# A change to a kernel

A Trainium2 kernel in Tile. Each change is traced through the code before it is run; then its result is given, and at the end why.

## The inputs

From the reference program:

~~~python
D_MODEL = 1024
BATCH = 1
SEQ = 512
DEPTH = 2
DEC_BATCH = 1
DEC_SEQ = 256
PAST_LEN = 128
HEAD_DIM = 64
A_WIDTH = D_MODEL // 2
A_HEADS = A_WIDTH // HEAD_DIM
B_WIDTH = D_MODEL - A_WIDTH
IN_AB = 3 * A_WIDTH + 3 * B_WIDTH
DILATED_BRANCHES = ((128, 1), (512, 4), (2048, 16))
CONV_WIDTH = 3
ROPE_THETA = 500000.0
ROPE_DIM = HEAD_DIM // 4
RWKV_HEAD = 64
RWKV_HEADS = D_MODEL // RWKV_HEAD
DECAY_LORA = 64
AAA_LORA = 64
GATE_LORA = 128
GN_EPS = 64e-5
N_MEM = 256
CA_HEADS = 4
CA_HEAD_DIM = D_MODEL // CA_HEADS
FF_RAW = -(-8 * D_MODEL // 3)
D_FF = -(-FF_RAW // 256) * 256
N_EVEN = (DEPTH + 1) // 2
N_ODD = DEPTH // 2
RMS_EPS = 1e-6
NEG_INF = -1e30
kernel_name = 'hybrid_dilated_conv_rwkv7_encoder'
~~~

The reference program's inputs, by name, type and shape:

~~~text
x_prompt: float32 [1, 512, 1024]
x_sample: float32 [1, 256, 1024]
mem_prompt: float32 [1, 256, 1024]
mem_sample: float32 [1, 256, 1024]
norm_mix: float32 [2, 1024]
norm_cross: float32 [2, 1024]
norm_mem: float32 [2, 1024]
norm_ffn: float32 [2, 1024]
norm_final: float32 [1024]
ab_w_in: float32 [1, 1024, 3072]
ab_w_out: float32 [1, 1024, 1024]
ab_conv: float32 [1, 3, 512]
rw_mu: float32 [1, 6, 1024]
rw_wr: float32 [1, 1024, 1024]
rw_wk: float32 [1, 1024, 1024]
rw_wv: float32 [1, 1024, 1024]
rw_wo: float32 [1, 1024, 1024]
rw_w0: float32 [1, 2, 1024]
rw_w1: float32 [1, 2, 1024, 64]
rw_w2: float32 [1, 2, 64, 1024]
rw_a0: float32 [1, 2, 1024]
rw_a1: float32 [1, 2, 1024, 64]
rw_a2: float32 [1, 2, 64, 1024]
rw_g1: float32 [1, 1024, 128]
rw_g2: float32 [1, 128, 1024]
rw_kk: float32 [1, 1024]
rw_ka: float32 [1, 1024]
rw_rk: float32 [1, 16, 64]
rw_lnx_w: float32 [1, 1024]
rw_lnx_b: float32 [1, 1024]
ca_wq: float32 [2, 1024, 1024]
ca_wkv: float32 [2, 1024, 2048]
ca_wo: float32 [2, 1024, 1024]
ffn_wgu: float32 [2, 1024, 5632]
ffn_wdown: float32 [2, 2816, 1024]
~~~

## The kernel

This version passes the check below. Parts that the changes do not touch are left out, as marked.

~~~python
from contextlib import ExitStack, contextmanager
import concourse.bass as bass
import concourse.tile as tile
from concourse import mybir
from concourse.masks import make_identity
F32 = mybir.dt.float32
F32R = mybir.dt.float32r
I32 = mybir.dt.int32
AF = mybir.ActivationFunctionType
OP = mybir.AluOpType
AX = mybir.AxisListType
PSUM = bass.MemoryType.PSUM
D = 1024
KT = 8
SP, SS = 512, 256
T = SP + SS
SEQS = ((0, SP), (SP, T))
NMEM = 256
DFF = 2816
RMS_EPS = 1e-6
class Net:
    def __init__(self, ctx, tc, a, xs=None):
        self.ctx, self.tc, self.nc, self.a = ctx, tc, tc.nc, a
        nc = self.nc
        pool = lambda name, bufs=1, **kw: ctx.enter_context(tc.tile_pool(name=name, bufs=bufs, **kw))
        self.cst = pool("cst")
        self.tp = pool("tp", 2)
        self.open_x()
        with self.dense():
            self.consts()
    def big(self, name):
        pool, n = self.bigs
        return pool.tile([128, 12 * 65], F32, name=name, tag="t", bufs=n)[:, :T]
    def open_x(self):
        self.res = self.tc.tile_pool(name="res", bufs=1, side="right")
        pool = self.res.__enter__()
        self.x = [pool.tile([128, T], F32, name=f"x{m}") for m in range(KT)]
    def close_x(self):
        self.res.__exit__(None, None, None)
        self.x = None
    @contextmanager
    def dense(self):
        with ExitStack() as c:
            pool = lambda name, bufs=1, **kw: c.enter_context(self.tc.tile_pool(name=name, bufs=bufs, reuse_waits="tile", **kw))
            self.wp = pool("wp", 2)
            self.xsp = pool("xsp")
            self.nrm = pool("nrm")
            self.bigs = pool("bigs"), 6
            self.pmm = pool("pmm", 3, space=PSUM)
            self.psm = pool("psm", 2, space=PSUM)
            yield
    @contextmanager
    def phase(self, name="ph"):
        with self.tc.tile_pool(name=name, bufs=1, reuse_waits="tile") as p:
            old, self.ph = getattr(self, "ph", None), p
            yield p
            self.ph = old
    def consts(self):
        nc, a = self.nc, self.a
        self.ident = self.cst.tile([128, 128], F32, name="ident")
        make_identity(nc, self.ident)
        self.ones = self.cst.tile([128, 128], F32, name="ones")
        nc.vector.memset(self.ones, 1.0)
        rows, self.col = [], {}
# ... lines 65 to 76 left out
        self.par = self.cst.tile([128, n_rows], F32, name="par")
        for t0 in range(0, n_rows, 128):
            n = min(128, n_rows - t0)
            stage = self.tp.tile([128, 128], F32, name="pstage", bufs=1)
# ... lines 81 to 90 left out
            ps = self.psm.tile([128, 128], F32, name="sm")
            nc.tensor.transpose(ps[:, :n], stage[:n, :], self.ident[:n, :n])
            nc.vector.tensor_copy(self.par[:, t0:t0 + n], ps[:, :n])
    def p(self, name, i, m):
        c = self.col[name] + i * 8 + m
        return self.par[:, c:c + 1]
    def load_x(self, srcs):
        nc = self.nc
        for src, (s0, s1) in zip(srcs, SEQS):
            for t0 in range(s0, s1, 128):
                st = self.ph.tile([128, D], F32, name="xstage", bufs=3)
                nc.sync.dma_start(st, src[t0 - s0:t0 - s0 + 128, :])
                for h in range(2):
                    ps = self.psm.tile([128, 4, 128], F32, name="sm")
                    for i in range(4):
                        nc.tensor.transpose(ps[:, i, :], st[:, (4 * h + i) * 128:(4 * h + i + 1) * 128], self.ident)
                    for i in range(4):
                        nc.any.tensor_copy(self.x[4 * h + i][:, t0:t0 + 128], ps[:, i, :])
    def rsqrt(self, v, n, eps, scale):
        nc = self.nc
        w = self.tp.tile([128, 16], F32, name="rs_w")
        nc.vector.tensor_scalar(w[:, :n], v, scale, eps, op0=OP.mult, op1=OP.add)
        return self.rsqrt_of(w, n)
    def rsqrt_of(self, w, n):
        nc = self.nc
        y = self.tp.tile([128, 16], F32, name="rs_y")
        t = self.tp.tile([128, 16], F32, name="rs_t")
        b = self.tp.tile([128, 16], I32, name="rs_b")
        nc.vector.tensor_single_scalar(b[:, :n], w[:, :n].bitcast(I32), 1, op=OP.arith_shift_right)
        nc.vector.tensor_scalar(y[:, :n].bitcast(I32), b[:, :n], -1.0, float(0x5f3759df), op0=OP.mult, op1=OP.add)
        for _ in range(4):
            nc.vector.tensor_mul(t[:, :n], y[:, :n], y[:, :n])
            nc.vector.scalar_tensor_tensor(t[:, :n], t[:, :n], -0.5, w[:, :n], op0=OP.mult, op1=OP.mult)
            nc.vector.scalar_tensor_tensor(y[:, :n], t[:, :n], 1.5, y[:, :n], op0=OP.add, op1=OP.mult)
        return y
    def spread(self, y, n):
        nc = self.nc
        bc = self.big("bc").rearrange("p (t c) -> p t c", t=6)
        nc.vector.tensor_copy(bc[:, :n], y[:, :n].unsqueeze(2).to_broadcast([128, n, 128]))
        ps = self.pmm.tile([128, T], F32, name="mm")
        for t in range(n):
            nc.tensor.transpose(ps[:, t * 128:(t + 1) * 128], bc[:, t, :], self.ident)
        r = self.nrm.tile([128, T], F32, name="rstd", bufs=2)
        nc.scalar.copy(r[:, :n * 128], ps[:, :n * 128])
        return r
    def rstd(self, acc, n=6):
        nc = self.nc
        ps = self.psm.tile([128, 8], F32, name="sm")
        for t in range(n):
            nc.tensor.matmul(ps[:, t:t + 1], lhsT=acc[:, t * 128:(t + 1) * 128], rhs=self.ones[:, 0:1],
                             start=True, stop=True)
        return self.spread(self.rsqrt(ps[:, :n], n, RMS_EPS, 1.0 / D), n)
    def split(self, src, g=None, n=T, tag="xs", bufs=16):
        nc = self.nc
        pool = self.xsp if tag == "xs" else self.ph
        hi = pool.tile([128, T], F32R, name=tag, bufs=bufs)
        lo = pool.tile([128, T], F32R, name=tag, bufs=bufs)
        if g is None:
            nc.scalar.copy(hi[:, :n], src)
            nc.vector.tensor_sub(lo[:, :n], src, hi[:, :n].bitcast(F32))
        else:
            nc.scalar.activation(hi[:, :n], src, AF.Copy, scale=g)
            nc.vector.scalar_tensor_tensor(lo[:, :n], src, g, hi[:, :n].bitcast(F32), op0=OP.mult, op1=OP.subtract)
        return hi[:, :n], lo[:, :n]
    def norm_in(self, name, l):
        nc = self.nc
        out, acc = [], None
        for m in range(KT):
            out.append(self.split(self.x[m], self.p(name, l, m)))
            sq = self.big("sq")
            if acc is None:
                acc = self.nrm.tile([128, T], F32, name="acc", bufs=1)
# ... lines 163 to 167 left out
    def wcols(self, w, r0, nk, c0, n):
        nc = self.nc
        W = min(n, 2048 // nk // 128 * 128)
        cw = min(W, 1024 // nk // 128 * 128)
        for g0 in range(c0, c0 + n, W):
            g = min(W, c0 + n - g0)
            raw = self.wp.tile([128, nk, W], F32, name="wraw", bufs=2)
            nc.sync.dma_start(raw[:, :, :g], w[r0:r0 + nk * 128, g0:g0 + g].rearrange("(k p) c -> p k c", p=128))
            yield from self.wsplit(raw, nk, g, cw)
    def wsplit(self, raw, nk, g, cw):
        nc = self.nc
        for j in range(0, g, cw):
            m = min(cw, g - j)
            hi = self.wp.tile([128, nk, cw], F32R, name="whi", bufs=3)
            lo = self.wp.tile([128, nk, cw], F32R, name="wlo", bufs=3)
            nc.scalar.copy(hi[:, :, :m], raw[:, :, j:j + m])
            nc.vector.tensor_sub(lo[:, :, :m], raw[:, :, j:j + m], hi[:, :, :m].bitcast(F32))
            for i in range(0, m, 128):
                yield hi[:, :, i:i + 128], lo[:, :, i:i + 128]
    def mm(self, ps, w, xs, start=True, stop=True, seqs=SEQS):
        nc = self.nc
        hi, lo = w
        n = len(xs)
        for k in range(n):
            xh, xl = xs[k]
            wh, wl = hi[:, k, :], lo[:, k, :]
            for s0, s1 in seqs:
                nc.tensor.matmul(ps[:, s0:s1], lhsT=wh, rhs=xh[:, s0:s1], start=start and k == 0, stop=False)
                nc.tensor.matmul(ps[:, s0:s1], lhsT=wh, rhs=xl[:, s0:s1], start=False, stop=False)
                nc.tensor.matmul(ps[:, s0:s1], lhsT=wl, rhs=xh[:, s0:s1], start=False, stop=stop and k == n - 1)
    def ffn(self, l):
# ... lines 199 to 201 left out
        for h0, h1 in ((0, 8), (8, 16), (16, 22)):
            hid = []
            for j in range(h0, h1, 2):
                wg = self.wcols(gu, 0, 8, j * 128, 256)
                wu = self.wcols(gu, 0, 8, DFF + j * 128, 256)
                for i in range(2):
                    pg = self.pmm.tile([128, T], F32, name="mm")
# ... lines 209 to 213 left out
                    pu = self.pmm.tile([128, T], F32, name="mm")
# ... lines 215 to 220 left out
            for m, w in enumerate(self.wcols(dn, h0 * 128, h1 - h0, 0, D)):
                ps = self.pmm.tile([128, T], F32, name="mm")
                self.mm(ps, w, hid)
                nc.vector.tensor_add(self.x[m], self.x[m], ps)
    def mem_kv(self, l):
        nc, a = self.nc, self.a
        ss = self.tp.tile([128, 4], F32, name="mss")
        st = []
        for t in range(4):
            st.append(self.mst.tile([128, D], F32, name="mst", bufs=4))
            nc.sync.dma_start(st[t], a[("mem_prompt", "mem_sample")[t // 2]][(t % 2) * 128:(t % 2) * 128 + 128, :])
            sq = self.mst.tile([128, D], F32, name="msq", bufs=1)
# ... lines 233 to 237 left out
        for m in range(KT):
            ps = self.psm.tile([128, 512], F32, name="sm")
# ... lines 240 to 242 left out
        K = self.kv.tile([128, KT, 512], F32, name="K")
        V = self.kv.tile([128, 4, D], F32, name="V")
        for m, w in enumerate(self.wcols(a["ca_wkv"][l], 0, 8, 0, 2 * D)):
            ps = self.pmm.tile([128, T], F32, name="mm")
# ... lines 247 to 253 left out
            p2 = self.psm.tile([128, 4, 128], F32, name="sm")
# ... lines 255 to 258 left out
    def ca(self, l, kv):
        nc, a = self.nc, self.a
        K, V = kv
        xs, rstd = self.norm_in("norm_cross", l)
        wq = self.wcols(a["ca_wq"][l], 0, 8, 0, D)
        for h in range(4):
            q = []
            for i in range(2):
                ps = self.pmm.tile([128, T], F32, name="mm")
                self.mm(ps, next(wq), xs)
                q.append(self.ph.tile([128, T], F32, name="q", bufs=3))
                nc.vector.tensor_mul(q[i], ps, rstd)
            pT = self.ph.tile([128, 2, T], F32, name="pT", bufs=1)
            for t2 in range(3):
                s = t2 // 2
                ps = self.psm.tile([128, 2, NMEM], F32, name="sm")
# ... lines 275 to 279 left out
                mx = self.tp.tile([128, 2], F32, name="mx")
                nc.vector.reduce_max(mx, ps, axis=AX.X, negate=True)
                nc.vector.tensor_scalar_mul(mx, mx, 1.0 / 16)
                p = self.ph.tile([128, 2, NMEM], F32, name="p", bufs=2)
                den = self.tp.tile([128, 2], F32, name="den")
# ... lines 285 to 290 left out
                p2 = self.psm.tile([128, 2, 2, 128], F32, name="sm")
# ... lines 292 to 296 left out
            for c in range(2):
                ps = self.pmm.tile([128, T], F32, name="mm")
# ... lines 299 to 303 left out
            for m, w in enumerate(self.wcols(a["ca_wo"][l], h * 256, 2, 0, D)):
                ps = self.pmm.tile([128, T], F32, name="mm")
                self.mm(ps, w, o)
                nc.vector.tensor_add(self.x[m], self.x[m], ps)
    def mixer0_tables(self, pool):
        nc, a = self.nc, self.a
        BF = mybir.dt.bfloat16
        NS = 896
        self.rot = [pool.tile([128, T], F32, name=f"rot{i}") for i in range(2)]
# ... lines 313 to 315 left out
        self.cnt = pool.tile([128, NS], BF, name="cnt")
        self.mask = pool.tile([128, NS], BF, name="mask")
        ph = self.ph
        d = ph.tile([128, NS], I32, name="d")
        b = ph.tile([128, NS], I32, name="b")
        df = ph.tile([128, NS], F32, name="df")
        f = ph.tile([128, NS], F32, name="f")
        g = ph.tile([128, NS], F32, name="g2")
# ... lines 324 to 339 left out
    def mixer0(self):
# ... lines 341 to 345 left out
        def proj(col, scale=1.0, tag="t", bufs=6):
            ps = self.pmm.tile([128, T], F32, name="mm")
            self.mm(ps, next(self.wcols(w_in, 0, 8, col, 128)), xs)
            z = self.big("z") if tag == "t" else self.ph.tile([128, T], F32, name="z", tag=tag, bufs=bufs)
            nc.vector.scalar_tensor_tensor(z, ps, scale, rstd, op0=OP.mult, op1=OP.mult)
            return z
        def rotary(z):
            r = self.big("r")
            nc.vector.stream_shuffle(r, z, shuf)
            nc.vector.tensor_mul(r, r, rot[1])
            nc.gpsimd.tensor_mul(z, z, rot[0])
            nc.vector.tensor_add(z, z, r)
            return z
        for p in range(4):
# ... lines 360 to 362 left out
            V = self.ph.tile([128, 6, 128], F32, name="V0", bufs=2)
            for h in range(2):
                ps = self.psm.tile([128, 3, 128], F32, name="sm")
# ... lines 366 to 368 left out
            py = self.pmm.tile([128, T], F32, name="mm")
            for h in range(2):
                hs = slice(64 * h, 64 * h + 64)
                pts = [self.ph.tile([128, 4, 512], F32, name="pT0", bufs=1), self.ph.tile([128, 2, 256], F32, name="pT1", bufs=1)]
                for s, (s0, s1) in enumerate(SEQS):
                    n = s1 - s0
                    pT = pts[s]
                    for t in range(n // 128):
                        off = 384 - 128 * t
                        ps = self.psm.tile([128, 512], F32, name="sm")
                        nc.tensor.matmul(ps[:, :n], lhsT=q[hs, s0 + t * 128:s0 + t * 128 + 128], rhs=k[hs, s0:s1],
                                         start=True, stop=True)
                        e = self.ph.tile([128, 512], F32, name="e", bufs=3)
                        mx = self.tp.tile([128, 1], F32, name="mx0")
# ... lines 383 to 385 left out
                        den = self.tp.tile([128, 1], F32, name="den0")
# ... lines 387 to 390 left out
                        p2 = self.psm.tile([128, 4, 128], F32, name="sm")
# ... lines 392 to 400 left out
            U = self.ph.tile([128, T + 4], F32, name="U")
# ... lines 402 to 416 left out
            for m in range(KT):
                ps = self.pmm.tile([128, T], F32, name="mm")
# ... lines 419 to 421 left out
    def cw(self, j, p):
        c = self.col["ab_conv"] + 4 * j + p
        return self.par[:, c:c + 1]
    def mixer1_tables(self, c):
        nc = self.nc
        v = c.tile([128, 128], F32, name="cmp")
        nc.gpsimd.iota(v, pattern=[[1, 128]], base=0, channel_multiplier=-1, allow_small_or_imprecise_dtypes=True)
        self.tri = c.tile([128, 2, 128], F32, name="tri")
# ... lines 430 to 436 left out
        self.blk = c.tile([128, 128], F32, name="blk")
# ... lines 438 to 440 left out
        self.fold = c.tile([128, 64], F32, name="fold")
# ... lines 442 to 444 left out
        self.head0 = c.tile([128, 12, 64], mybir.dt.bfloat16, name="head0")
# ... lines 446 to 448 left out
        self.ka = c.tile([128, 2, 8], F32, name="ka2")
        nc.vector.tensor_scalar(self.ka[:, 0, :], self.par[:, k0:k0 + 8], 0.5, None, op0=OP.mult)
        nc.vector.tensor_scalar(self.ka[:, 1, :], self.par[:, k0:k0 + 8], -0.5, 1.0, op0=OP.mult, op1=OP.add)
        self.half = c.tile([128, 4, 8], F32, name="half")
# ... lines 453 to 456 left out
    def mixer1_proj(self, dram, lora):
# ... lines 458 to 460 left out
        for m in range(KT):
            sq = self.big("sq")
            xsave.append(dram.tile([128, T], F32, name=f"xsave{m}"))
            nc.sync.dma_start(xsave[m], self.x[m])
            if acc is None:
                acc = self.nrm.tile([128, T], F32, name="acc", bufs=1)
# ... lines 467 to 472 left out
        for m in range(KT):
            z = self.ph.tile([128, T + 4], F32, name=f"xn{m}")
# ... lines 475 to 485 left out
        def mixed(i):
            out = []
            for m in range(KT):
                t = self.big("xi")
                for j, (s0, s1) in enumerate(SEQS):
                    o = 1 + 2 * j
                    nc.vector.scalar_tensor_tensor(t[:, s0:s1], self.x[m][:, s0:s1], self.p("rw_mu", i, m),
                                                   xn[m][:, s0 + o:s1 + o], op0=OP.mult, op1=OP.add)
                out.append(self.split(t))
            return out
        def first(w, i):
            raw = self.wp.tile([128, KT, 128], F32, name="wraw", bufs=2)
            if len(w.shape) == 3:
                for d in range(2):
                    nc.sync.dma_start(raw[:, :, 64 * d:64 * d + 64], w[d].rearrange("(k p) c -> p k c", p=128))
            else:
                nc.sync.dma_start(raw, w.rearrange("(k p) c -> p k c", p=128))
            ps = self.pmm.tile([128, T], F32, name="mm")
            self.mm(ps, next(self.wsplit(raw, KT, 128, 128)), mixed(i))
            return ps
        L = [lora.tile([128, T], F32, name=f"l{n}") for n in "wag"]
        nc.scalar.activation(L[2], first(a["rw_g1"][0], 5), AF.Tanh, scale=0.5)
        nc.vector.tensor_scalar(L[2], L[2], 0.5, 0.5, op0=OP.mult, op1=OP.add)
# ... lines 509 to 511 left out
        for n, i, w in (("v", 3, "rw_wv"), ("k", 2, "rw_wk"), ("r", 0, "rw_wr")):
            xs = mixed(i)
            for m, wc in enumerate(self.wcols(a[w][0], 0, 8, 0, D)):
                ps = self.pmm.tile([128, T], F32, name="mm")
# ... lines 516 to 518 left out
                rkv[n, m] = dram.tile([128, T], F32, name=f"{n}{m}")
                nc.sync.dma_start(rkv[n, m], t)
        return xsave, L, rkv
    def head_rsqrt(self, sq, eps, scale, clamp=None):
        nc = self.nc
        ps = self.psm.tile([128, 6, 2], F32, name="sm")
        for t in range(6):
            nc.tensor.matmul(ps[:, t, :], lhsT=sq[:, t * 128:(t + 1) * 128], rhs=self.blk[:, 0:128:64],
                             start=True, stop=True)
        w = self.tp.tile([128, 16], F32, name="rs_w")
        f = ps.rearrange("p t h -> p (t h)")
        if clamp is None:
            nc.vector.tensor_scalar(w[:, :12], f, scale, eps, op0=OP.mult, op1=OP.add)
        else:
            nc.vector.tensor_scalar(w[:, :12], f, clamp, None, op0=OP.max)
        y = self.rsqrt_of(w, 12)
        bc = self.big("bc2").rearrange("p (t h c) -> p t h c", t=6, h=2)
        nc.vector.tensor_copy(bc, y[:, :12].rearrange("p (t h) -> p t h", h=2).unsqueeze(3).to_broadcast([128, 6, 2, 64]))
        out = self.pmm.tile([128, T], F32, name="mm")
        for t in range(6):
            nc.tensor.transpose(out[:, t * 128:(t + 1) * 128], bc[:, t].rearrange("p h c -> p (h c)"), self.ident)
        return out
    def mixer1_scan(self, L, rkv, zs):
        nc, a, ph = self.nc, self.a, self.ph
        KAPPA = 0.6065306597126334
        NC_ = 12
        self.bigs = ph, 8
        t6 = self.big
        c12 = lambda t: t.rearrange("p (c t) -> p c t", c=NC_)
        flat = lambda t: t.rearrange("p a t -> p (a t)")
        lohi = [slice(0, 64), slice(64, 128)]
        steps = [(s, s + 4) if s < 8 else (s, s - 8) for s in range(NC_)]
        X_ = [ph.tile([128, 24, 64], F32, name=f"Xinv{i}") for i in range(2)]
        XL = ph.tile([128, 32, 32], F32, name="XL")
        nc.vector.memset(XL, 0.0)
        for X in X_:
            nc.vector.memset(X, 0.0)
        for p in range(KT):
            io = {}
            for n in ("k", "r"):
                io[n] = ph.tile([128, T], F32, name="io" + n, bufs=1)
                nc.sync.dma_start(io[n], rkv[n, p])
            k, r = io["k"], io["r"]
            v2 = ph.tile([128, NC_, 2, 64], F32, name="v2", bufs=2)
            v = v2[:, :, 1, :]
            nc.sync.dma_start(v, c12(rkv["v", p]))
            w2 = ph.tile([128, 3, 128], F32, name="w2r", bufs=2)
            cs = slice(128 * p, 128 * p + 128)
            for i, n in enumerate(("rw_w2", "rw_a2")):
                for d in range(2):
                    nc.sync.dma_start(w2[64 * d:64 * d + 64, i, :], a[n][0, d][:, cs])
            nc.sync.dma_start(w2[:, 2, :], a["rw_g2"][0][:, cs])
            nc.scalar.copy(v2[:, 0:8, 0, :], v[:, 0:8, :][:, ::-1, ::-1])
            nc.scalar.copy(v2[:, 8:12, 0, :], v[:, 8:12, :][:, ::-1, ::-1])
            kk = t6("kk")
            nc.scalar.activation(kk, k, AF.Copy, scale=self.p("rw_kk", 0, p))
            sq = t6("kksq")
            nc.scalar.activation(sq, kk, AF.Square)
            rn = self.head_rsqrt(sq, 0.0, 1.0, 1e-24)
            nkk = t6("nkk")
            nc.vector.scalar_tensor_tensor(nkk, kk, -1.0, rn, op0=OP.mult, op1=OP.mult)
            AR, BK = [], []
            dec = ph.tile([128, 2, NC_], F32, name="dec", bufs=2)
            ks = None
            for d in range(2):
                rows = lohi[d]
                def second(i):
                    ps = self.pmm.tile([128, T], F32, name="mm")
                    for s0, s1 in SEQS:
                        nc.tensor.matmul(ps[:, s0:s1], lhsT=w2[rows, i, :], rhs=L[i][rows, s0:s1], start=True, stop=True)
                    th = t6("th")
                    nc.scalar.activation(th[:, ::-1] if d else th, ps, AF.Tanh, scale=0.5, bias=self.half[:, 2 * i + d, p:p + 1])
                    return th
                rv = (lambda t: t[:, ::-1]) if d else (lambda t: t)
                sg = second(0)
                nc.vector.tensor_scalar(sg, sg, 0.5, 0.5, op0=OP.mult, op1=OP.add)
                cu = t6("cu")
                nc.vector.tensor_tensor_scan(cu, self.head0.rearrange("p c t -> p (c t)"), sg, 0.0, OP.mult, OP.add)
                E = ph.tile([128, NC_ * 65], F32, name="E", tag="t", bufs=8).rearrange("p (c t) -> p c t", c=NC_)
                nc.vector.memset(E[:, :, 0:1], 1.0)
                nc.scalar.activation(E[:, :, 1:65], c12(cu), AF.Exp, scale=-KAPPA)
                Ei = t6("Ei")
                nc.scalar.activation(Ei, cu, AF.Exp, scale=KAPPA)
                nc.vector.tensor_copy(dec[:, d, :], E[:, :, 64])
                ar = ph.tile([128, NC_, 2, 64], F32, name=f"ar{d}", bufs=2)
                bk = ph.tile([128, NC_, 2, 64], F32, name=f"bk{d}", bufs=1)
                nc.gpsimd.tensor_mul(ar[:, :, d, :], c12(rv(nkk)), E[:, :, 0:64])
                nc.gpsimd.tensor_mul(ar[:, :, 1 - d, :], c12(rv(r)), E[:, :, 1:65])
                th = second(1)
                ka = t6("kka")
                nc.vector.scalar_tensor_tensor(ka, th, 1.0, rv(nkk), op0=OP.add, op1=OP.mult)
                nc.vector.scalar_tensor_tensor(bk[:, :, d, :], c12(ka), -0.5, c12(Ei), op0=OP.mult, op1=OP.mult)
# ... lines 611 to 617 left out
                AR.append(ar)
                BK.append(bk)
            nc.gpsimd.tensor_mul(ks, ks, r)
            rk = self.tp.tile([128, 128], F32, name="rk")
            nc.vector.tensor_scalar_mul(rk, self.blk, self.p("rw_rk", 0, p))
            ps = self.pmm.tile([128, T], F32, name="mm")
            for s0, s1 in SEQS:
                nc.tensor.matmul(ps[:, s0:s1], lhsT=rk, rhs=ks[:, s0:s1], start=True, stop=True)
            bv = ph.tile([128, T], F32, name="bv", bufs=2)
            nc.vector.tensor_mul(c12(bv), c12(ps), v)
            Gp = ph.tile([128, 8, 2, 2, 128], F32, name="Gp", bufs=2)
            Gs = ph.tile([128, 4, 2, 2, 128], F32, name="Gs", bufs=1)
            G = [Gp[:, s] for s in range(8)] + [Gs[:, s] for s in range(4)]
            for s, cd in enumerate(steps):
                for h in range(2):
                    ps = self.pg.tile([128, 2, 128], F32, name="pg")
                    for d in range(2):
                        nc.tensor.matmul(ps[:, d, :], lhsT=flat(BK[d][lohi[h], cd[d]]), rhs=flat(AR[d][lohi[h], cd[d]]),
                                         start=True, stop=True)
                    nc.vector.tensor_mul(G[s][:, h], ps, self.tri)
            for q in range(4):
                d, f = q // 2, (q % 2) * 32
                qs = slice(32 * q, 32 * q + 32)
                for g, u, n in ((Gp, 0, 8), (Gs, 16, 4)):
                    nc.scalar.copy(XL[qs, u:u + 2 * n, :].rearrange("p (s h) i -> p s h i", h=2),
                                   g[qs, :, :, d, 64 * d + f:64 * d + f + 32])
            BT = []
            for d in range(2):
                nc.gpsimd.tensor_mul(BK[d].rearrange("p c a t -> p c (a t)"), BK[d].rearrange("p c a t -> p c (a t)"),
                                     dec[:, d, :].unsqueeze(2).to_broadcast([128, NC_, 128]))
            for s, cd in enumerate(steps):
                ps = self.psm.tile([128, 2, 128], F32, name="sm")
                for d in range(2):
                    nc.tensor.transpose(ps[:, d, :], flat(BK[d][:, cd[d]]), self.ident)
                bt = ph.tile([128, 2, 128], F32, name="BT", bufs=16)
                nc.scalar.copy(bt, ps)
                BT.append(bt)
            ln = ph.tile([128, 32, 32], F32, name="lane", bufs=1)
            nc.vector.transpose(ln, XL.rearrange("p u i -> p i u"))
            tmp = ph.tile([128, 256], F32, name="lt2", bufs=1)
            for j in range(1, 31):
                n = 31 - j
                m = tmp[:, :n * j].rearrange("p (i c) -> p i c", c=j)
                nc.vector.tensor_mul(m, ln[:, j + 1:, j:j + 1].to_broadcast([128, n, j]), ln[:, j:j + 1, 0:j].to_broadcast([128, n, j]))
                nc.vector.tensor_add(ln[:, j + 1:, 0:j], ln[:, j + 1:, 0:j], m)
            nc.vector.memset(ln.rearrange("p i j -> p (i j)")[:, 0:1024:33], 1.0)
            X = X_[p % 2]
            X1 = ph.tile([128, 32, 32], F32, name="X1", bufs=1)
            xt = XL
            nc.vector.transpose(xt.rearrange("p u i -> p i u"), ln)
            nc.vector.transpose(X1.rearrange("p u j -> p j u"), ln.rearrange("p i j -> p j i"))
            for q in range(4):
                qs, f = slice(32 * q, 32 * q + 32), (q % 2) * 32
                nc.vector.tensor_copy(X[qs, :, f:f + 32], xt[qs, 0:24, :])
            Y = ln[:, 0:24, :]
            quart = lambda d, i: slice(64 * d + 32 * i, 64 * d + 32 * i + 32)
            ps = self.pmm.tile([128, 24, 32], F32, name="mm")
            for s in range(NC_):
                for d in range(2):
                    for h in range(2):
                        nc.tensor.matmul(ps[quart(d, 1), 2 * s + h, :], lhsT=G[s][quart(d, 0), h, d, quart(d, 1)],
                                         rhs=X1[quart(d, 0), 2 * s + h, :], start=True, stop=True,
                                         tile_position=(64 * d, 64 * d + 32))
            for d in range(2):
                nc.scalar.copy(Y[quart(d, 1)], ps[quart(d, 1)])
            ps = self.pmm.tile([128, 24, 32], F32, name="mm")
            for s in range(NC_):
                for d in range(2):
                    for h in range(2):
                        nc.tensor.matmul(ps[quart(d, 0), 2 * s + h, :], lhsT=Y[quart(d, 1), 2 * s + h, :],
                                         rhs=xt[quart(d, 1), 2 * s + h, :], start=True, stop=True,
# ... lines 689 to 691 left out
            yt = ph.tile([128, NC_, 128], F32, name="yt", bufs=1)
            order = [(q, i) for i in range(8) for q in ((0, 1) if i < 4 else (0,))]
            st = [None, None]
            for q, i in order:
                s = i + 8 * q
                cd = steps[s]
                g, bt = G[s], BT[s]
                uv = ph.tile([128, 2, 128], F32, name="UV", bufs=4)
                ps = self.psm.tile([128, 128], F32, name="sm")
# ... lines 701 to 703 left out
                last = i == (7, 3)[q]
                S0 = st[q]
                C = self.pc.tile([128, 512], F32, name="C")
                P = C[:, 0:256].rearrange("p (d v) -> p d v", d=2)
                U = C[:, 256:384]
                Sp = C[:, 384:512].rearrange("p (d v) -> p d v", d=2)
                def mm(o, lhsT, rhs, start=False):
                    nc.tensor.matmul(o, lhsT=lhsT, rhs=rhs, start=start, stop=False, skip_group_check=True)
                for d in range(2):
                    for h in range(2):
                        mm(P[lohi[d], d, lohi[h]], g[lohi[1 - d], h, d, lohi[d]], uv[lohi[1 - d], d, lohi[h]], h == 0)
# ... lines 715 to 717 left out
                R = ph.tile([128, 128], F32, name="R", bufs=3)
# ... lines 719 to 725 left out
                if not last:
# ... lines 727 to 729 left out
                    S1 = ph.tile([128, 2, 128], F32, name="S", bufs=4)
# ... lines 731 to 740 left out
                for d in range(2):
                    for h in range(2):
                        mm(P[lohi[1 - d], d, lohi[h]], g[:, h, d, lohi[1 - d]], uv[:, d, lohi[h]])
# ... lines 744 to 746 left out
            ps = self.pmm.tile([128, T], F32, name="mm")
# ... lines 748 to 751 left out
            ps = self.pmm.tile([128, T], F32, name="mm")
# ... lines 753 to 757 left out
            rn = self.head_rsqrt(sq, 64e-5, 1.0 / 64)
# ... lines 759 to 761 left out
            ps = self.pmm.tile([128, T], F32, name="mm")
# ... lines 763 to 766 left out
    def mixer1_out(self, xsave, zs):
        nc = self.nc
        z = []
        for m in range(KT):
            t = self.big("zt")
            nc.sync.dma_start(t, zs[m])
            z.append(self.split(t))
        for m in range(KT):
            nc.sync.dma_start(self.x[m], xsave[m])
        for m, w in enumerate(self.wcols(self.a["rw_wo"][0], 0, 8, 0, D)):
            ps = self.pmm.tile([128, T], F32, name="mm")
            self.mm(ps, w, z)
            nc.vector.tensor_add(self.x[m], self.x[m], ps)
    def mixer1(self):
        tc = self.tc
        with tc.tile_pool(name="spill", bufs=1, space=bass.MemoryType.DRAM) as dram:
            zs = [dram.tile([128, T], F32, name=f"zs{m}") for m in range(KT)]
            with tc.tile_pool(name="lora", bufs=1) as lora:
# ... lines 785 to 788 left out
                with ExitStack() as c:
                    pool = lambda name, bufs: c.enter_context(tc.tile_pool(name=name, bufs=bufs, space=PSUM, reuse_waits="tile"))
# ... lines 791 to 796 left out
    def final_norm(self):
        nc = self.nc
        acc = self.nrm.tile([128, T], F32, name="acc", bufs=1)
# ... lines 800 to 809 left out
    def store_x(self, outs):
        nc = self.nc
        for out, (s0, s1) in zip(outs, SEQS):
            for t0 in range(s0, s1, 128):
                st = self.ph.tile([128, D], F32, name="xstage", bufs=3)
                for h in range(2):
                    ps = self.psm.tile([128, 4, 128], F32, name="sm")
                    for i in range(4):
                        nc.tensor.transpose(ps[:, i, :], self.x[4 * h + i][:, t0:t0 + 128], self.ident)
                    nc.any.tensor_copy(st[:, h * 512:(h + 1) * 512], ps)
                nc.sync.dma_start(out[t0 - s0:t0 - s0 + 128, :], st)
def go(n, xs, ys, subs, final=False):
    with n.dense(), n.phase():
        n.load_x(xs)
    for l, sub in subs:
        if sub == "mix" and l == 0:
            with n.dense(), n.tc.tile_pool(name="m0c", bufs=1) as m0c:
                with n.phase():
                    n.mixer0_tables(m0c)
                with n.phase():
                    n.mixer0()
        elif sub == "mix":
            n.mixer1()
        elif sub == "ca":
            with n.dense(), n.tc.tile_pool(name="kv", bufs=1) as n.kv:
                with n.tc.tile_pool(name="mst", bufs=1) as n.mst:
                    kv = n.mem_kv(l)
                with n.phase():
                    n.ca(l, kv)
        elif sub == "ffn":
            with n.dense(), n.phase():
                n.ffn(l)
    with n.dense(), n.phase():
        if final:
            n.final_norm()
        n.store_x(ys)
    n.close_x()
def shape_constants():
    import numpy as np
    inv = (np.float32(500000.0) ** (np.float32(-2.0) * np.arange(8, dtype=np.float32) / np.float32(16))).astype(np.float32)
    ang = inv[:, None] * np.arange(SP, dtype=np.float32)[None, :]
    rot = np.zeros((2, 128, SP), np.float32)
    rot[0] = 1.0
    for h in (0, 64):
        rot[0, h:h + 8] = rot[0, h + 8:h + 16] = np.cos(ang)
        rot[1, h:h + 8] = -np.sin(ang)
        rot[1, h + 8:h + 16] = np.sin(ang)
    return {"rot": rot}
ALL = ((0, "mix"), (0, "ca"), (0, "ffn"), (1, "mix"), (1, "ca"), (1, "ffn"))
def kernel(**inputs):
# ... lines 860 to 864 left out
    for name, v in list(inputs.items()) + list(shape_constants().items()):
        v = np.ascontiguousarray(v)
        arrays[f"in_{name}_dram"] = v
        ap = nc.dram_tensor(f"in_{name}_dram", v.shape, mybir.dt.from_np(v.dtype), kind="ExternalInput").ap()
        a[name] = ap[0] if name[:2] in ("x_", "me") else ap
    ys = [nc.dram_tensor(f"out_{i}_dram", (1, n, D), F32, kind="ExternalOutput").ap() for i, n in enumerate((SP, SS))]
# ... lines 871 to 875 left out
~~~

## The check

Each version is built for the chip and then run in the instruction-level simulator with its race detector on. The run must end, and the outputs must be finite and agree with the reference within bounds. A version can fail by a data race, a semaphore race, a deadlock, NaN or inf, wrong values, a read of memory that it has not written, or a refusal by the build. The simulator fills memory that was never written with NaN and refuses most reads of bytes that still belong to an earlier tile. Tile gives a tile its slot at its first write; tiles of one tag take their slots in the order in which the code first writes them, while other ready work may be reordered; a deadlock over slots is found when the kernel is built.

## Change 1, to the kernel above

~~~diff
--- before.py
+++ after.py
@@ -547,13 +547,14 @@
         c12 = lambda t: t.rearrange("p (c t) -> p c t", c=NC_)
         flat = lambda t: t.rearrange("p a t -> p (a t)")
         lohi = [slice(0, 64), slice(64, 128)]
+        quart = lambda d, i: slice(64 * d + 32 * i, 64 * d + 32 * i + 32)
         steps = [(s, s + 4) if s < 8 else (s, s - 8) for s in range(NC_)]
-        X_ = [ph.tile([128, 24, 64], F32, name=f"Xinv{i}") for i in range(2)]
+        X_ = [ph.tile([128, 24, 64], F32, name=f"Xinv{i}") for i in range(1)]
         XL = ph.tile([128, 32, 32], F32, name="XL")
         nc.vector.memset(XL, 0.0)
         for X in X_:
             nc.vector.memset(X, 0.0)
-        for p in range(KT):
+        def prep(p, o):
             io = {}
             for n in ("k", "r"):
                 io[n] = ph.tile([128, T], F32, name="io" + n, bufs=1)
@@ -562,49 +563,53 @@
             v2 = ph.tile([128, NC_, 2, 64], F32, name="v2", bufs=2)
             v = v2[:, :, 1, :]
             nc.sync.dma_start(v, c12(rkv["v", p]))
-            w2 = ph.tile([128, 3, 128], F32, name="w2r", bufs=2)
+            w2 = ph.tile([128, 3, 128], F32, name="w2r", bufs=3)
             cs = slice(128 * p, 128 * p + 128)
             for i, n in enumerate(("rw_w2", "rw_a2")):
                 for d in range(2):
                     nc.sync.dma_start(w2[64 * d:64 * d + 64, i, :], a[n][0, d][:, cs])
             nc.sync.dma_start(w2[:, 2, :], a["rw_g2"][0][:, cs])
-            nc.scalar.copy(v2[:, 0:8, 0, :], v[:, 0:8, :][:, ::-1, ::-1])
-            nc.scalar.copy(v2[:, 8:12, 0, :], v[:, 8:12, :][:, ::-1, ::-1])
             kk = t6("kk")
             nc.scalar.activation(kk, k, AF.Copy, scale=self.p("rw_kk", 0, p))
             sq = t6("kksq")
             nc.scalar.activation(sq, kk, AF.Square)
-            rn = self.head_rsqrt(sq, 0.0, 1.0, 1e-24)
-            nkk = t6("nkk")
-            nc.vector.scalar_tensor_tensor(nkk, kk, -1.0, rn, op0=OP.mult, op1=OP.mult)
+            yield
             AR, BK = [], []
             dec = ph.tile([128, 2, NC_], F32, name="dec", bufs=2)
+            o.update(AR=AR, BK=BK, dec=dec, v2=v2, w2=w2)
             ks = None
+            def second(i, d):
+                rows = lohi[d]
+                ps = self.pmm.tile([128, T], F32, name="mm")
+                for s0, s1 in SEQS:
+                    nc.tensor.matmul(ps[:, s0:s1], lhsT=w2[rows, i, :], rhs=L[i][rows, s0:s1], start=True, stop=True)
+                th = t6("th")
+                nc.scalar.activation(th[:, ::-1] if d else th, ps, AF.Tanh, scale=0.5, bias=self.half[:, 2 * i + d, p:p + 1])
+                return th
             for d in range(2):
-                rows = lohi[d]
-                def second(i):
-                    ps = self.pmm.tile([128, T], F32, name="mm")
-                    for s0, s1 in SEQS:
-                        nc.tensor.matmul(ps[:, s0:s1], lhsT=w2[rows, i, :], rhs=L[i][rows, s0:s1], start=True, stop=True)
-                    th = t6("th")
-                    nc.scalar.activation(th[:, ::-1] if d else th, ps, AF.Tanh, scale=0.5, bias=self.half[:, 2 * i + d, p:p + 1])
-                    return th
                 rv = (lambda t: t[:, ::-1]) if d else (lambda t: t)
-                sg = second(0)
+                sg = second(0, d)
                 nc.vector.tensor_scalar(sg, sg, 0.5, 0.5, op0=OP.mult, op1=OP.add)
                 cu = t6("cu")
                 nc.vector.tensor_tensor_scan(cu, self.head0.rearrange("p c t -> p (c t)"), sg, 0.0, OP.mult, OP.add)
+                yield
                 E = ph.tile([128, NC_ * 65], F32, name="E", tag="t", bufs=8).rearrange("p (c t) -> p c t", c=NC_)
                 nc.vector.memset(E[:, :, 0:1], 1.0)
                 nc.scalar.activation(E[:, :, 1:65], c12(cu), AF.Exp, scale=-KAPPA)
                 Ei = t6("Ei")
                 nc.scalar.activation(Ei, cu, AF.Exp, scale=KAPPA)
                 nc.vector.tensor_copy(dec[:, d, :], E[:, :, 64])
+                if d == 0:
+                    rn = self.head_rsqrt(sq, 0.0, 1.0, 1e-24)
+                    nkk = kk
+                    nc.vector.scalar_tensor_tensor(nkk, kk, -1.0, rn, op0=OP.mult, op1=OP.mult)
+                yield
                 ar = ph.tile([128, NC_, 2, 64], F32, name=f"ar{d}", bufs=2)
-                bk = ph.tile([128, NC_, 2, 64], F32, name=f"bk{d}", bufs=1)
+                bk = ph.tile([128, NC_, 2, 64], F32, name=f"bk{d}", bufs=2)
                 nc.gpsimd.tensor_mul(ar[:, :, d, :], c12(rv(nkk)), E[:, :, 0:64])
                 nc.gpsimd.tensor_mul(ar[:, :, 1 - d, :], c12(rv(r)), E[:, :, 1:65])
-                th = second(1)
+                th = second(1, d)
+                yield
                 ka = t6("kka")
                 nc.vector.scalar_tensor_tensor(ka, th, 1.0, rv(nkk), op0=OP.add, op1=OP.mult)
                 nc.vector.scalar_tensor_tensor(bk[:, :, d, :], c12(ka), -0.5, c12(Ei), op0=OP.mult, op1=OP.mult)
@@ -617,101 +622,124 @@
                     nc.gpsimd.tensor_add(ks, ks, th[:, ::-1])
                 AR.append(ar)
                 BK.append(bk)
+                yield
             nc.gpsimd.tensor_mul(ks, ks, r)
             rk = self.tp.tile([128, 128], F32, name="rk")
             nc.vector.tensor_scalar_mul(rk, self.blk, self.p("rw_rk", 0, p))
             ps = self.pmm.tile([128, T], F32, name="mm")
             for s0, s1 in SEQS:
                 nc.tensor.matmul(ps[:, s0:s1], lhsT=rk, rhs=ks[:, s0:s1], start=True, stop=True)
-            bv = ph.tile([128, T], F32, name="bv", bufs=2)
+            bv = ph.tile([128, T], F32, name="bv", bufs=3)
             nc.vector.tensor_mul(c12(bv), c12(ps), v)
-            Gp = ph.tile([128, 8, 2, 2, 128], F32, name="Gp", bufs=2)
-            Gs = ph.tile([128, 4, 2, 2, 128], F32, name="Gs", bufs=1)
-            G = [Gp[:, s] for s in range(8)] + [Gs[:, s] for s in range(4)]
+            o["bv"] = bv
+            yield
+            o["G"] = G = ph.tile([128, NC_, 2, 2, 128], F32, name="G", bufs=2)
             for s, cd in enumerate(steps):
                 for h in range(2):
                     ps = self.pg.tile([128, 2, 128], F32, name="pg")
                     for d in range(2):
                         nc.tensor.matmul(ps[:, d, :], lhsT=flat(BK[d][lohi[h], cd[d]]), rhs=flat(AR[d][lohi[h], cd[d]]),
                                          start=True, stop=True)
-                    nc.vector.tensor_mul(G[s][:, h], ps, self.tri)
+                    nc.vector.tensor_mul(G[:, s, h], ps, self.tri)
+                if s % 2:
+                    yield
             for q in range(4):
                 d, f = q // 2, (q % 2) * 32
                 qs = slice(32 * q, 32 * q + 32)
-                for g, u, n in ((Gp, 0, 8), (Gs, 16, 4)):
-                    nc.scalar.copy(XL[qs, u:u + 2 * n, :].rearrange("p (s h) i -> p s h i", h=2),
-                                   g[qs, :, :, d, 64 * d + f:64 * d + f + 32])
-            BT = []
+                nc.scalar.copy(XL[qs, 0:24, :].rearrange("p (s h) i -> p s h i", h=2),
+                               G[qs, :, :, d, 64 * d + f:64 * d + f + 32])
+            nc.scalar.copy(v2[:, 0:8, 0, :], v[:, 0:8, :][:, ::-1, ::-1])
+            nc.scalar.copy(v2[:, 8:12, 0, :], v[:, 8:12, :][:, ::-1, ::-1])
             for d in range(2):
                 nc.gpsimd.tensor_mul(BK[d].rearrange("p c a t -> p c (a t)"), BK[d].rearrange("p c a t -> p c (a t)"),
                                      dec[:, d, :].unsqueeze(2).to_broadcast([128, NC_, 128]))
-            for s, cd in enumerate(steps):
-                ps = self.psm.tile([128, 2, 128], F32, name="sm")
-                for d in range(2):
-                    nc.tensor.transpose(ps[:, d, :], flat(BK[d][:, cd[d]]), self.ident)
-                bt = ph.tile([128, 2, 128], F32, name="BT", bufs=16)
-                nc.scalar.copy(bt, ps)
-                BT.append(bt)
+            yield
+        def inverse(p, o):
             ln = ph.tile([128, 32, 32], F32, name="lane", bufs=1)
+            o["ln"] = ln
             nc.vector.transpose(ln, XL.rearrange("p u i -> p i u"))
             tmp = ph.tile([128, 256], F32, name="lt2", bufs=1)
+            yield
             for j in range(1, 31):
                 n = 31 - j
                 m = tmp[:, :n * j].rearrange("p (i c) -> p i c", c=j)
                 nc.vector.tensor_mul(m, ln[:, j + 1:, j:j + 1].to_broadcast([128, n, j]), ln[:, j:j + 1, 0:j].to_broadcast([128, n, j]))
                 nc.vector.tensor_add(ln[:, j + 1:, 0:j], ln[:, j + 1:, 0:j], m)
+                if j % 2:
+                    yield
             nc.vector.memset(ln.rearrange("p i j -> p (i j)")[:, 0:1024:33], 1.0)
-            X = X_[p % 2]
-            X1 = ph.tile([128, 32, 32], F32, name="X1", bufs=1)
-            xt = XL
-            nc.vector.transpose(xt.rearrange("p u i -> p i u"), ln)
+            X1 = o["X1"] = ph.tile([128, 32, 32], F32, name="X1", bufs=1)
+            nc.vector.transpose(XL.rearrange("p u i -> p i u"), ln)
             nc.vector.transpose(X1.rearrange("p u j -> p j u"), ln.rearrange("p i j -> p j i"))
+            yield
+        def merge(p, o):
+            ln, X1, G = o["ln"], o["X1"], o["G"]
+            X = o["X"] = X_[0]
             for q in range(4):
                 qs, f = slice(32 * q, 32 * q + 32), (q % 2) * 32
-                nc.vector.tensor_copy(X[qs, :, f:f + 32], xt[qs, 0:24, :])
+                nc.vector.tensor_copy(X[qs, :, f:f + 32], XL[qs, 0:24, :])
             Y = ln[:, 0:24, :]
-            quart = lambda d, i: slice(64 * d + 32 * i, 64 * d + 32 * i + 32)
             ps = self.pmm.tile([128, 24, 32], F32, name="mm")
             for s in range(NC_):
                 for d in range(2):
                     for h in range(2):
-                        nc.tensor.matmul(ps[quart(d, 1), 2 * s + h, :], lhsT=G[s][quart(d, 0), h, d, quart(d, 1)],
+                        nc.tensor.matmul(ps[quart(d, 1), 2 * s + h, :], lhsT=G[quart(d, 0), s, h, d, quart(d, 1)],
                                          rhs=X1[quart(d, 0), 2 * s + h, :], start=True, stop=True,
                                          tile_position=(64 * d, 64 * d + 32))
             for d in range(2):
                 nc.scalar.copy(Y[quart(d, 1)], ps[quart(d, 1)])
+            yield
             ps = self.pmm.tile([128, 24, 32], F32, name="mm")
             for s in range(NC_):
                 for d in range(2):
                     for h in range(2):
                         nc.tensor.matmul(ps[quart(d, 0), 2 * s + h, :], lhsT=Y[quart(d, 1), 2 * s + h, :],
-                                         rhs=xt[quart(d, 1), 2 * s + h, :], start=True, stop=True,
+                                         rhs=XL[quart(d, 1), 2 * s + h, :], start=True, stop=True,
                                          tile_position=(64 * d + 32, 64 * d))
             for d in range(2):
                 nc.scalar.copy(X[quart(d, 0), :, 32:64], ps[quart(d, 0)])
-            yt = ph.tile([128, NC_, 128], F32, name="yt", bufs=1)
+            yield
+        def chain(p, o):
+            G, X, AR, BK, dec, v2 = o["G"], o["X"], o["AR"], o["BK"], o["dec"], o["v2"]
+            yt = o["yt"] = ph.tile([128, NC_, 128], F32, name="yt", bufs=1)
             order = [(q, i) for i in range(8) for q in ((0, 1) if i < 4 else (0,))]
             st = [None, None]
-            for q, i in order:
+            def mm(o, lhsT, rhs, start=False):
+                nc.tensor.matmul(o, lhsT=lhsT, rhs=rhs, start=start, stop=False, skip_group_check=True)
+            def ahead(q, i):
                 s = i + 8 * q
                 cd = steps[s]
-                g, bt = G[s], BT[s]
+                last = i == (7, 3)[q]
+                bt = None
+                if not last:
+                    ps = self.psm.tile([128, 2, 128], F32, name="sm")
+                    for d in range(2):
+                        nc.tensor.transpose(ps[:, d, :], flat(BK[d][:, cd[d]]), self.ident)
+                    bt = ph.tile([128, 2, 128], F32, name="BT", bufs=4)
+                    nc.scalar.copy(bt, ps)
                 uv = ph.tile([128, 2, 128], F32, name="UV", bufs=4)
                 ps = self.psm.tile([128, 128], F32, name="sm")
                 nc.tensor.transpose(ps, flat(v2[:, s]), self.ident)
                 for d in range(2):
                     nc.scalar.copy(uv[lohi[1 - d], d, :], ps[lohi[1 - d], :])
+                return bt, uv
+            nxt = ahead(*order[0])
+            for n, (q, i) in enumerate(order):
+                s = i + 8 * q
+                cd = steps[s]
+                bt, uv = nxt
+                if n + 1 < len(order):
+                    nxt = ahead(*order[n + 1])
+                yield
                 last = i == (7, 3)[q]
                 S0 = st[q]
                 C = self.pc.tile([128, 512], F32, name="C")
                 P = C[:, 0:256].rearrange("p (d v) -> p d v", d=2)
                 U = C[:, 256:384]
                 Sp = C[:, 384:512].rearrange("p (d v) -> p d v", d=2)
-                def mm(o, lhsT, rhs, start=False):
-                    nc.tensor.matmul(o, lhsT=lhsT, rhs=rhs, start=start, stop=False, skip_group_check=True)
                 for d in range(2):
                     for h in range(2):
-                        mm(P[lohi[d], d, lohi[h]], g[lohi[1 - d], h, d, lohi[d]], uv[lohi[1 - d], d, lohi[h]], h == 0)
+                        mm(P[lohi[d], d, lohi[h]], G[lohi[1 - d], s, h, d, lohi[d]], uv[lohi[1 - d], d, lohi[h]], h == 0)
                 if S0 is not None:
                     for d in range(2):
                         mm(P[:, d, :], flat(AR[d][:, cd[d]]), S0[:, d, :])
@@ -740,30 +768,48 @@
                     st[q] = S1
                 for d in range(2):
                     for h in range(2):
-                        mm(P[lohi[1 - d], d, lohi[h]], g[:, h, d, lohi[1 - d]], uv[:, d, lohi[h]])
+                        mm(P[lohi[1 - d], d, lohi[h]], G[:, s, h, d, lohi[1 - d]], uv[:, d, lohi[h]])
                 for d in range(2):
                     nat = cd[0] if d == 0 else 11 - cd[1]
                     nc.scalar.copy(yt[lohi[1 - d], nat, :], P[lohi[1 - d], d, :])
+                yield
+        def tail(p, o):
+            yt, w2, bv = o["yt"], o["w2"], o["bv"]
             ps = self.pmm.tile([128, T], F32, name="mm")
             for c in range(NC_):
                 nc.tensor.matmul(ps[:, 64 * c:64 * c + 64], lhsT=yt[:, c, :], rhs=self.fold, start=True, stop=True)
             y = t6("y")
             nc.scalar.copy(y, ps)
+            yield
             ps = self.pmm.tile([128, T], F32, name="mm")
             for s0, s1 in SEQS:
                 nc.tensor.matmul(ps[:, s0:s1], lhsT=self.blk, rhs=y[:, s0:s1], start=True, stop=True)
             nc.vector.scalar_tensor_tensor(y, ps, -1.0 / 64, y, op0=OP.mult, op1=OP.add)
             sq = t6("ysq")
             nc.scalar.activation(sq, y, AF.Square)
+            yield
             rn = self.head_rsqrt(sq, 64e-5, 1.0 / 64)
             nc.vector.tensor_mul(y, y, rn)
             nc.scalar.activation(y, y, AF.Identity, scale=self.p("rw_lnx_w", 0, p), bias=self.p("rw_lnx_b", 0, p))
             nc.gpsimd.tensor_add(y, y, bv)
+            yield
             ps = self.pmm.tile([128, T], F32, name="mm")
             for s0, s1 in SEQS:
                 nc.tensor.matmul(ps[:, s0:s1], lhsT=w2[:, 2, :], rhs=L[2][:, s0:s1], start=True, stop=True)
             nc.vector.tensor_mul(y, y, ps)
             nc.sync.dma_start(zs[p], y)
+            yield
+        st = [{} for _ in range(KT)]
+        weave(prep(0, st[0]))
+        weave(inverse(0, st[0]))
+        weave(merge(0, st[0]), prep(1, st[1]))
+        for p in range(KT):
+            more = [inverse(p + 1, st[p + 1])] if p + 1 < KT else []
+            weave(chain(p, st[p]), *more)
+            more = [merge(p + 1, st[p + 1])] if p + 1 < KT else []
+            if p + 2 < KT:
+                more.append(prep(p + 2, st[p + 2]))
+            weave(tail(p, st[p]), *more)
     def mixer1_out(self, xsave, zs):
         nc = self.nc
         z = []
@@ -818,6 +864,10 @@
                         nc.tensor.transpose(ps[:, i, :], self.x[4 * h + i][:, t0:t0 + 128], self.ident)
                     nc.any.tensor_copy(st[:, h * 512:(h + 1) * 512], ps)
                 nc.sync.dma_start(out[t0 - s0:t0 - s0 + 128, :], st)
+def weave(*parts):
+    parts = list(parts)
+    while parts:
+        parts = [g for g in parts if next(g, True) is None]
 def go(n, xs, ys, subs, final=False):
     with n.dense(), n.phase():
         n.load_x(xs)
~~~

### Trace

1. Hunks in order.
- `quart` moves up; `X_` shrinks from 2 to 1; the loop over p becomes the generator `prep(p, o)`.
- In `prep`: `w2r` 2→3, the reversed `v2` copies move late, `head_rsqrt` moves into d == 0, `nkk = kk` in place, `second(i, d)`, `bk{d}` 1→2, yields.
- `bv` 2→3; `Gp`/`Gs` become `G` [128,12,2,2,128] with 2 slots; the XL copy covers 0:24 at once; the `BT` transposes leave `prep`.
- `inverse` (lane, lt2, X1, XL in place), `merge` (X, PSUM tag mm), `chain` (`ahead` one step early, `BT` 16→4, `last` skips bt), `tail`, the driver, `weave`.

2. `weave`: `next(g, True) is None`. A bare `yield` gives None and keeps the generator; exhaustion gives True and drops it. Each call runs every part to its end. Order: prep 0; inverse 0; merge 0 with prep 1; chain 0 with inverse 1; tail 0, merge 1, prep 2; and so on to p = 7, where `more` is empty in both calls. For p = 6, inverse(7) and merge(7) run and no prep does.

3. Is XL, a single buffer, overwritten too early? In merge(p+1) with prep(p+2), merge reads `XL[qs, 0:24, :]` in round 1 and as `rhs=XL[quart(d, 1), ...]` in round 2. prep yields once after sq, four times per d, once after bv, then six times over the G loop; its XL copy is issued in about round 16. The write follows both reads in code order and Tile adds the WAR wait. inverse(p+2) starts in a later `weave`. Closed.

4. XL contents: s = 0..11, h = 0..1 gives u = 0..23. Old Gs went to u = 16..23, which is s = 8..11; the same places. u = 24..31 start from the memset data and take the round trip through `ln`, as before. Source `G[qs, :, :, d, a:b]` is [32,12,2,32]: a partition and three free dims, matching the output.

5. Single X: chain(p) reads X; merge(p+1) writes it in the following `weave`. Its writes are the diagonal blocks and `X[quart(d, 0), :, 32:64]`, the same places each p, and the remainder keeps the initial memset zero. `ln` and `X1`: inverse(p+1) writes them while chain(p) runs, and merge(p), their last reader, has ended. Closed by the driver's order.

6. Two-slot tiles. prep(2) writes its G, ar, bk, dec and v2 alongside tail(0). Tail unpacks only `yt, w2, bv`, so the p = 0 copies of those five saw their last reads in chain(0). w2 and bv are read by tail(0) while p = 1 and p = 2 are live: three slots each, enough. yt has one slot; chain(1) writes it after tail(0).

7. Could tag "t" with 8 slots deadlock? Tail and prep share it. Round 1: y, kk, sq. Round 2: ysq, sg, cu, for 6 tiles. Round 3: tail's bc2 is the seventh, E the eighth, Ei the ninth. By then ysq and bc2 have passed their last use and sg ended at the scan, none waiting on a later tile. Prep's bc2 comes with y, kk, E, Ei live (sq just read). Round 4: th, with y, kk, E, Ei. At ka in d == 1 the live set is kk, ks, Ei, th, ka: five, with tail finished. Code order always leaves a slot, and slots in a tag are given in that order, so no cycle.

8. PSUM tags: each `mm` tile is consumed before the next yield (`second` ends in its activation; `rn` is read at once; each merge ps is copied before its yield). `sm` tiles in `ahead` are copied immediately. C is allocated after one yield and finished before the next, so in code order no foreign code splits its accumulation; separate live tiles never share a bank. Closed without needing the hidden pool counts.

9. `nkk = kk`: sq reads kk in round 1; the in-place multiply is in d == 0 before the yield leading to `ar`. Every printed read of nkk follows. Is sq still held when `head_rsqrt` runs? It is a named live tile whose later read keeps its slot. Lines 611 to 616 are partly hidden and are not guessed at.

10. `ahead`: bt for step n+1 is made while step n holds its own, so two of four slots; UV likewise. `BK[d]` is scaled by dec at the end of prep, before any chain, so BT still holds scaled values. For last steps (i = 7 with q = 0, i = 3 with q = 1) bt is None; the state update sits in `if not last`. v2's reversed half is written by the late ACT copies at prep's end, before the first transpose in chain(p). Lines 719 to 740 are partly hidden.

11. Operands: `G[:, s, h]` is [128,2,128], matching ps and tri; `G[quart(d, 0), s, h, d, quart(d, 1)]` is [32,32], starting at partition 64d, matching `tile_position`. GpSimd multiplies touch only SBUF. `st` in chain is local, and `o` inside `mm` shadows harmlessly.

12. Space, bytes per partition. G +8192, bk +12288, bv +3072, w2 +1536, X −6144, BT −12288: +6656. ph: XL 4096, X 6144, t 8×3136 = 25088, io 6144, v2 12288, w2 4608, dec 192, ar 24576, bk 24576, bv 9216, G 49152, BT 4096, lane 4096, lt2 1024, X1 4096, yt 6144, UV 4096, R 1536, S 4096: 195264. Others: L 9216; tables 512+1024+512+256+1536+64+128 = 4032; ident and ones 1024; tp about 2368. That is 211904 before `par`. The usable space is about 212,800, leaving about 900, or about 225 rows of par. The row list is hidden; the named parameters suggest about 200 rows, 832 bytes, giving 212736. x must be closed here, since with its 24576 even the passing version would exceed the limit. It fits narrowly, with par and hidden allocations the uncertainty.

13. Weighing: no ordering, slot or shape fault was met. The riskiest new access is XL reused by prep(p+2) while merge(p+1) still reads it, closed by merge's two rounds against prep's sixteenth. The remaining doubt is the tight SBUF total. The forecast is a pass.

Verdict before the run: it passes the check (chance of passing: 81 in 100).

### Result

The version passed the check.

## Why change 1 passed

A near version deadlocked:

~~~text
DeadlockException: Deadlock detected!
Tile w2r_12690 (needed by I-12691, InstDMACopy from kernel.py::570) is waiting for a slot of tag 'w2r' (without tag= or offset=, a tile's tag is its name) of pool 'ph' (bufs=2); all of that tag's slots are held by w2r_11486, w2r_11833.
Tile iok_13605 (needed by I-13606, InstDMACopy from kernel.py::561) is waiting for a slot of tag 'iok' (without tag= or offset=, a tile's tag is its name) of pool 'ph' (bufs=1); all of that tag's slots are held by iok_12684.
[cut]
~~~

From that version to this one:

~~~diff
--- before.py
+++ after.py
@@ -564,5 +564,5 @@
             v = v2[:, :, 1, :]
             nc.sync.dma_start(v, c12(rkv["v", p]))
-            w2 = ph.tile([128, 3, 128], F32, name="w2r", bufs=2)
+            w2 = ph.tile([128, 3, 128], F32, name="w2r", bufs=3)
             cs = slice(128 * p, 128 * p + 128)
             for i, n in enumerate(("rw_w2", "rw_a2")):
@@ -630,5 +630,5 @@
             for s0, s1 in SEQS:
                 nc.tensor.matmul(ps[:, s0:s1], lhsT=rk, rhs=ks[:, s0:s1], start=True, stop=True)
-            bv = ph.tile([128, T], F32, name="bv", bufs=2)
+            bv = ph.tile([128, T], F32, name="bv", bufs=3)
             nc.vector.tensor_mul(c12(bv), c12(ps), v)
             o["bv"] = bv
@@ -810,5 +810,5 @@
             if p + 2 < KT:
                 more.append(prep(p + 2, st[p + 2]))
-            weave(*more, tail(p, st[p]))
+            weave(tail(p, st[p]), *more)
     def mixer1_out(self, xsave, zs):
         nc = self.nc
~~~

The easiest place to break is `w2`, tag `w2r`. `prep(2)` fills it in its first segment, but `tail(0)` reads `lhsT=w2[:, 2, :]` only in its fourth. Item 1 has been filled too, so three items are live in code order. `name="w2r", bufs=3` holds all three.

The near version had `bufs=2`. Its message says `w2r_12690` waits while `w2r_11486` and `w2r_11833` hold both slots; these are likely items 2, 0 and 1.

The message is cut, so the rest of the cycle is likely rather than named. In segment 2, `second(0, d)` of `prep(2)` writes an `mm` tile with a matmul that needs the new `w2`. The fourth-segment `mm` tile of `tail(0)`, whose matmul would free the old `w2`, comes later in that tag's order. Neither can go first.

The deciding rule is stated under the check: one tag's tiles are first written in code order. The lifetimes come from the code. The third slot removes the first wait.

Calling `tail` first in `weave` does not move its fourth segment ahead of the first segment of `prep`, so two slots with that order would likely still deadlock (not run). The near version never reached a chip.

The trace in hindsight. Step 6 decided it, by counting three live `w2` tiles. Its "bv are read by tail(0) while p = 1 and p = 2 are live" is false for p = 2. `tail(0)` reads `bv` in segment 3, and `prep(2)` first writes it in segment 10, so two are live at that read in code order.

Steps 3 and 13 put the XL copy in "about round 16" and "prep's sixteenth". Sixteen yields precede it, so it is in segment 17; the conclusion stands.

Step 7 tested tag "t" alone, while the near cycle likely spans `w2r` and `mm`. Its `ks` lifetime rests on left-out lines.

Step 12's sums recount to 6656, 195264 and 211904. Its `par` size was a guess and its closed x an inference from the version that passed; the pass settles that the kernel fits.

To carry over. When a loop body becomes interleaved generators, count for each tag the items live between the first write in the newest part and the last read in the oldest. Then check whether that last read queues, in a shared tag such as `mm`, behind work that needs the new tile.
